# A change to a kernel

A Trainium2 kernel in raw Bass. Each change is traced through the code before it is run; then its result is given, and at the end why.

## The inputs

From the reference program:

~~~python
D_MODEL = 1024
BATCH = 1
SEQ = 512
DEPTH = 2
CHUNK = 64
N_MIXERS = 4
GROUP_W = D_MODEL // N_MIXERS
RET_HEADS = 4
RET_DIM = GROUP_W // RET_HEADS
SWA_Q_HEADS = 4
SWA_KV_HEADS = 2
SWA_DIM = GROUP_W // SWA_Q_HEADS
SWA_WINDOW = 128
SWA_PREV_CHUNKS = SWA_WINDOW // CHUNK - 1
MLA_HEADS = 4
MLA_NOPE = GROUP_W // MLA_HEADS
MLA_ROPE = MLA_NOPE // 2
MLA_V = GROUP_W // MLA_HEADS
MLA_Q_RANK = 3 * GROUP_W // 4
MLA_KV_RANK = GROUP_W // 2
QBLOCK = 128
S5_GROUP_CH = 16
S5_GROUPS = GROUP_W // S5_GROUP_CH
S5_STATE = 64
XA_HEADS = 4
XA_DIM = D_MODEL // XA_HEADS
MEM_TOKENS = 256
PEER_HEADS = 8
PEER_NKEYS = 128
PEER_EXPERTS = PEER_NKEYS * PEER_NKEYS
PEER_TOPK = 16
PEER_HALF = 128
PEER_BLOCK = 128
ROPE_THETA = 10000.0
EPS = 1e-6
NEG = -1e30
RET_COLS = 4 * RET_HEADS * RET_DIM
SWA_COLS = SWA_Q_HEADS * SWA_DIM + 2 * SWA_KV_HEADS * SWA_DIM
MLA_COLS = MLA_Q_RANK + MLA_KV_RANK + MLA_ROPE
S5_COLS = GROUP_W
N_IN = RET_COLS + SWA_COLS + MLA_COLS + S5_COLS
~~~

The reference program's inputs, by name, type and shape:

~~~text
x: float32 [1, 512, 1024]
mem: float32 [1, 256, 1024]
positions: int32 [1, 512]
g_mix: float32 [2, 1024]
w_in: float32 [2, 1024, 2144]
swa_sinks: float32 [2, 4]
swa_gq: float32 [2, 64]
swa_gk: float32 [2, 64]
mla_g_cq: float32 [2, 192]
mla_g_ckv: float32 [2, 128]
mla_w_uq: float32 [2, 192, 384]
mla_w_ukv: float32 [2, 128, 512]
mla_gq: float32 [2, 96]
mla_gk: float32 [2, 96]
s5_a_re: float32 [2, 16, 64]
s5_a_im: float32 [2, 16, 64]
s5_log_dt: float32 [2, 16]
s5_b_re: float32 [2, 16, 64, 16]
s5_b_im: float32 [2, 16, 64, 16]
s5_c_re: float32 [2, 16, 16, 64]
s5_c_im: float32 [2, 16, 16, 64]
s5_d: float32 [2, 256]
s5_w_glu: float32 [2, 256, 512]
g_out: float32 [2, 1024]
w_out: float32 [2, 1024, 1024]
g_xa: float32 [2, 1024]
g_mem: float32 [2, 1024]
xa_wq: float32 [2, 1024, 1024]
xa_wk: float32 [2, 1024, 1024]
xa_wv: float32 [2, 1024, 1024]
xa_wo: float32 [2, 1024, 1024]
xa_gq: float32 [2, 256]
xa_gk: float32 [2, 256]
g_ffn: float32 [2, 1024]
peer_wq: float32 [2, 1024, 2048]
peer_keys: float32 [2, 8, 2, 128, 128]
peer_u: float32 [2, 16384, 1024]
peer_v: float32 [2, 16384, 1024]
~~~

## The kernel

This version passes the check below. Parts that the changes do not touch are left out, as marked.

~~~python
import math
import numpy as np
import concourse.bass as bass
from concourse import mybir
from contextlib import ExitStack
F32 = mybir.dt.float32
I32 = mybir.dt.int32
U32 = mybir.dt.uint32
F32R = mybir.dt.float32r
ALU = mybir.AluOpType
ACT = mybir.ActivationFunctionType
AX = mybir.AxisListType
P = 128
DM = 1024
SEQ = 512
# ... lines 16 to 21 left out
NH = 4
# ... lines 23 to 30 left out
TWO_PI = 2 * math.pi
# ... lines 32 to 36 left out
class Tally:
    def __init__(self):
        self.n = 0
    def one(self):
        self.n += 1
        return 1
def bcast(ap, axis, n):
    v = ap.unsqueeze(axis)
    shape = list(v.shape)
    shape[axis] = n
    return v.to_broadcast(shape)
# ... lines 48 to 51 left out
    def at(self, name):
        v = self.i[name][bass.ds(self.layer, 1)]
        axes = " ".join("abcde"[:len(v.shape) - 1])
        rest = axes[2:]
        return v.rearrange(f"o {axes} -> (o a) {rest}") if rest else v.rearrange("o a -> (o a)")
    def section_ends(self):
        self.nc.all_engine_barrier(sems_to_clear=self.all_sems)
def reduce_angle(e, done, tl, ang, turns_i, turns_f, red):
    c1 = 6.28125
    c2 = round((TWO_PI - c1) * 2.0 ** 21) / 2.0 ** 21
# ... lines 62 to 68 left out
    e.scalar_tensor_tensor(out=red, in0=turns_f, scalar=-c1, in1=ang, op0=ALU.mult, op1=ALU.add).then_inc(done, tl.one())
    e.wait_ge(done, tl.n)
    e.scalar_tensor_tensor(out=red, in0=turns_f, scalar=-c2, in1=red, op0=ALU.mult, op1=ALU.add).then_inc(done, tl.one())
# ... lines 72 to 83 left out
def rotate(e, done, tl, o1, o2, x1, x2, c, s, t1, t2):
# ... lines 85 to 87 left out
    e.tensor_tensor(o1, t1, t2, ALU.subtract).then_inc(done, tl.one())
# ... lines 89 to 106 left out
def norm_vector(e, done, tl, tiles, gains, xn, ss, ms, rs, squares_ready, to_root, rooted, rows_ready, loads=()):
# ... lines 108 to 132 left out
def high_part(e, n, k, dst, pe_jobs, highs):
    e.wait_ge(pe_jobs, n + 1)
    e.activation(dst, k.bank[n % 8][:, :].rearrange("p (k t) -> p k t", k=4), ACT.Copy).then_inc(highs, 1)
def low_part(e, n, k, high, dst, highs, count, freed):
    e.wait_ge(highs, count)
    e.tensor_tensor(dst, k.bank[n % 8][:, :].rearrange("p (k t) -> p k t", k=4), high.bitcast(F32), ALU.subtract).then_inc(freed, 1)
def quarter(a, t, half):
    return a[:, half * 4:half * 4 + 4, t * P:(t + 1) * P]
class Stream:
    RAW, SPLIT = 4, 4
    def __init__(self, k, name, ctx, sems, blocks):
# ... lines 144 to 147 left out
        self.rounded, self.split, self.used = sems[0:3]
        self.loaded = sems[3:3 + self.RAW]
# ... lines 150 to 157 left out
    def round_block(self, e, b, pe_jobs, lo=0, hi=KT):
        width = self.blocks[b][2]
        for i in range(KT * b + lo, KT * b + hi):
# ... lines 161 to 167 left out
            e.activation(self.high[:, i % self.SPLIT, 0:width], self.raw[:, i % self.RAW, 0:width], ACT.Copy).then_inc(self.rounded, 1)
    def low_block(self, e, b):
        width = self.blocks[b][2]
        for i in range(KT * b, KT * (b + 1)):
            e.wait_ge(self.rounded, i + 1)
            e.tensor_tensor(self.low[:, i % self.SPLIT, 0:width], self.raw[:, i % self.RAW, 0:width],
                            self.high[:, i % self.SPLIT, 0:width].bitcast(F32), ALU.subtract).then_inc(self.split, 1)
    def multiply(self, e, b, high, low, columns, owners, freed, pe_jobs):
# ... lines 176 to 178 left out
        for q in range(KT):
            i = KT * b + q
            e.wait_ge(self.split, i + 1)
            for j in range(jobs):
                some = slice(j * P, (j + 1) * P)
                dst = self.k.bank[(first + j) % 8]
                for m, (ours, theirs) in enumerate(((self.high, high), (self.low, high), (self.high, low))):
# ... lines 186 to 194 left out
class Unit:
    def __init__(self, scores, nk, scale, mask, sink, values, width, out):
        self.scores, self.nk, self.scale, self.mask, self.sink = scores, nk, scale, mask, sink
# ... lines 198 to 205 left out
def attend_job(units, s, kind):
    n = 0
    for q in range(s + 1):
        for k, there in enumerate((q < len(units), T_LAG <= q < len(units) + T_LAG, q >= O_LAG)):
# ... lines 210 to 233 left out
def attend_vector(e, k, units, base, owners, done, tl, pe_jobs, vector_freed, s_ring, m, negm, sums, rsum, esink,
                  s_ready, p_ready, sink_ready):
    for s in range(len(units) + O_LAG):
        if s < len(units):
# ... lines 238 to 243 left out
            if u.mask is None:
                e.tensor_scalar(dst, src, u.scale, None, ALU.mult).then_inc(vector_freed, 1)
            else:
                e.scalar_tensor_tensor(out=dst, in0=src, scalar=u.scale, in1=u.mask, op0=ALU.mult, op1=ALU.add).then_inc(vector_freed, 1)
# ... lines 248 to 269 left out
def attend_scalar(e, k, units, base, pe_jobs, scalar_freed, s_ring, p_ring, pt_ring, negm, sums, esink,
                  s_ready, p_ready, sink_ready):
    for s in range(len(units) + T_LAG):
# ... lines 273 to 281 left out
                         accum_out=sums[:, s:s + 1]).then_inc(p_ready, 1)
        old = s - T_LAG
        if old >= 0:
            u, n = units[old], base + attend_job(units, s, 1)
            e.wait_ge(pe_jobs, n + 1)
            if old >= RING:
# ... lines 288 to 297 stand in the diff
    with ExitStack() as c:
        g = k.sb("g_mix", [P, DM], ctx=c)
        xn = k.sb("xn", [P, TT, DM], ctx=c)
        hh, hl = (k.sb(n, [P, KT, SEQ], F32R, ctx=c) for n in ("m_hh", "m_hl"))
        ss, ms, rs = (k.sb(n, [P, 8], ctx=c) for n in ("ss", "ms", "rs"))
        w_in = k.at("w_in").rearrange("(k p) n -> p k n", p=P)
# ... lines 304 to 319 stand in the diff
                e.activation(dt[:, :], dt[:, :], ACT.Exp).then_inc(dt_ready, 1)
                e.wait_ge(adt_ready, 1)
                e.activation(s5.mag[:, :], adt[:, :], ACT.Exp).then_inc(exp_ready, 1)
                e.wait_ge(angle_ready, 1)
                e.activation(s5.sn[:, :], red[:, :], ACT.Sin).then_inc(sine_ready, 1)
                e.activation(s5.cs[:, :], cred[:, :], ACT.Sin).then_inc(sine_ready, 1)
                norm_scalar(e, [k.x_sb[:, t, :] for t in range(TT)], q1[:, 0:4, :].rearrange("p a b -> p (a b)"),
# ... lines 327 to 332 left out
                for b, (col, width) in enumerate(blocks):
                    if b + 1 < len(blocks):
                        stream.round_block(e, b + 1, pe_jobs)
                    for t in range(TT if b < 4 else 2):
                        n = 8 + 4 * b + t
                        e.wait_ge(pe_jobs, n + 1)
                        dst = z[:, t, col:col + width] if b < 4 else uT[:, t, :]
                        e.activation(dst, k.bank[n % 8][:, 0:dst.shape[1]], ACT.Copy).then_inc(scalar_freed, 1)
            @block.vector
            def _(e):
                tl = Tally()
                done = vec
# ... lines 345 to 365 left out
                e.tensor_tensor(nr[:, :], s5.mag[:, :], s5.cs[:, :], ALU.mult).then_inc(done, tl.one())
                e.tensor_tensor(th[:, :], s5.mag[:, :], s5.sn[:, :], ALU.mult).then_inc(done, tl.one())
# ... lines 368 to 374 left out
                e.wait_ge(done, tl.n)
                e.tensor_tensor(s5.zr[:, :], t1[:, :], den[:, :], ALU.mult).then_inc(done, tl.one())
                e.wait_ge(done, tl.n)
                e.tensor_tensor(t1[:, :], th[:, :], are[:, :], ALU.mult).then_inc(done, tl.one())
                e.tensor_tensor(t2[:, :], nr[:, :], aim[:, :], ALU.mult).then_inc(done, tl.one())
                e.wait_ge(done, tl.n)
# ... lines 381 to 386 stand in the diff
            def _(e):
                tl = Tally()
                E = s5.E
                e.memset(E[:, 0, :, 0:1], 1.0).then_inc(pool, tl.one())
                e.memset(E[:, 1, :, 0:1], 0.0).then_inc(pool, tl.one())
                e.wait_ge(sine_ready, 2)
                e.tensor_copy(pw[:, 0, :], s5.cs[:, :]).then_inc(pool, tl.one())
                e.tensor_copy(pw[:, 1, :], s5.sn[:, :]).then_inc(pool, tl.one())
# ... lines 395 to 397 left out
                while n < SEQ:
                    pr, pi = (bcast(pw[:, at + x, :], 2, n) for x in range(2))
                    a, b = q1[:, :, 0:n], q2[:, :, 0:n]
                    er, ei = E[:, 0, :, 0:n], E[:, 1, :, 0:n]
                    for dst, u, v, op in ((0, pr, pi, ALU.subtract), (1, pi, pr, ALU.add)):
                        e.tensor_tensor(a, er, u, ALU.mult).then_inc(pool, tl.one())
                        e.tensor_tensor(b, ei, v, ALU.mult).then_inc(pool, tl.one())
# ... lines 405 to 407 left out
                    if 2 * n < SEQ:
                        r, m = pw[:, at, :], pw[:, at + 1, :]
                        a, b = q1[:, 0, 0:8], q2[:, 0, 0:8]
# ... lines 411 to 413 left out
                        e.wait_ge(pool, tl.n)
                        e.tensor_tensor(pw[:, nxt, :], a, b, ALU.subtract).then_inc(pool, tl.one())
                        e.wait_ge(pool, tl.n)
                        e.tensor_tensor(a, r, m, ALU.mult).then_inc(pool, tl.one())
                        e.wait_ge(pool, tl.n)
                        e.tensor_tensor(pw[:, nxt + 1, :], a, a, ALU.add).then_inc(pool, tl.one())
# ... lines 420 to 425 stand in the diff
                    t, half = n // 2, n % 2
                    e.wait_ge(rows_ready, t + 1)
                    transpose_job(e, k.bank[n], [xn[:, t, (half * 4 + q) * P:(half * 4 + q + 1) * P] for q in range(4)],
                                  k.ident[:, :], pe_jobs)
                e.wait_ge(vector_freed, 8)
                for b in range(len(blocks)):
                    stream.multiply(e, b, hh, hl, b == 4, owners, freed, pe_jobs)
# ... lines 433 to 478 stand in the diff
                e.wait_ge(bu_read, 8)
                for t in range(TT):
# ... lines 481 to 517 stand in the diff
                    e.scalar_tensor_tensor(out=a1[:, :] if q else a2[:, :], in0=uT[:, q, :], scalar=d[:, q:q + 1],
                                           in1=k.bank[6 + q][:, :], op0=ALU.mult, op1=ALU.add).then_inc(d_ready, 1)
                for t in range(TT):
                    e.wait_ge(sig_ready, t + 1)
# ... lines 522 to 552 stand in the diff
                for t in range(TT):
                    e.wait_ge(pe_jobs, 16 + t + 1)
                    e.activation(sig[:, t, :], k.bank[t][:, GW:2 * GW], ACT.Sigmoid).then_inc(sig_ready, 1)
        k.section_ends()
def retention(k, z, y):
    nc = k.nc
    m_loaded, pe_jobs, vec, rows_ready, vector_freed, scalar_freed, silu_ready, to_root, rooted = k.sems[:9]
    owners = ["A"] * 8 + ["V"] * 16 + ["A"] * 4
    freed = {"V": vector_freed, "A": scalar_freed}
    widths = [SEQ - P * j for j in range(TT)]
    starts = [sum(widths[:j]) for j in range(TT)]
    with ExitStack() as c:
        rot = k.sb("r_rot", [P, TT, 8, HD], ctx=c)
        t1, t2 = (k.sb(n, [P, TT, 8, HD // 2], ctx=c) for n in ("r_t1", "r_t2"))
        rT = k.sb("r_T", [HD, 8, SEQ], ctx=c)
        mask = k.sb("r_mask", [P, NH, SEQ], ctx=c)
# ... lines 569 to 572 left out
        with nc.Block() as block:
# ... lines 574 to 577 left out
            def _(e):
                tl = Tally()
                done = vec
                for t in range(TT):
                    qk = z[:, t, 0:512].rearrange("p (h two d) -> p h two d", h=8, two=2)
                    o_ = rot[:, t, :, :].rearrange("p h (two d) -> p h two d", two=2)
                    cos, sin = bcast(k.cos[:, t, :], 1, 8), bcast(k.sin[:, t, :], 1, 8)
# ... lines 585 to 598 left out
                e.tensor_tensor(cen[:, :, :], o[:, :, :], bcast(mu[:, :], 2, HD), ALU.subtract).then_inc(done, tl.one())
# ... lines 600 to 608 left out
                e.tensor_tensor(sq[:, :, :], cen[:, :, :], bcast(rs[:, :], 2, HD), ALU.mult).then_inc(done, tl.one())
# ... lines 610 to 614 left out
            def _(e):
                e.activation(sg[:, :, :], z[:, :, C_RG:C_RG + GW], ACT.Silu).then_inc(silu_ready, 1)
                for n in range(8):
                    e.wait_ge(pe_jobs, n + 1)
                    e.activation(rT[:, n, :], k.bank[n % 8][0:HD, :], ACT.Copy).then_inc(scalar_freed, 1)
                for n in range(24, 28):
                    e.wait_ge(pe_jobs, n + 1)
                    t = n - 24
                    e.activation(o[:, t * NH:(t + 1) * NH, :], k.bank[n % 8][:, 0:GW].rearrange("p (h d) -> p h d", h=NH),
                                 ACT.Copy).then_inc(scalar_freed, 1)
# ... lines 625 to 627 left out
            def _(e):
# ... lines 629 to 631 left out
                for n in range(8, 24):
# ... lines 633 to 635 left out
                    matmul_job(e, k.bank[n % 8][:, 0:widths[j]],
                               [(rT[:, 4 + h, j * P:(j + 1) * P], rT[:, h, j * P:SEQ])], pe_jobs)
# ... lines 638 to 648 left out
def window_and_latent(k, z, y):
    nc = k.nc
    p_loaded, pe_jobs, vec, win_ready, lat_ready, vector_freed, scalar_freed, to_root, rooted, full_ready, \
        s_ready, p_ready, sink_ready, w_loaded, pool, squares_made, win_root, hrs_ready, keys_ready = k.sems[:19]
# ... lines 653 to 655 left out
    with ExitStack() as c:
        def sb(name, shape, dt=F32):
            return k.sb("a_" + name, shape, dt, ctx=c)
        gw, gq, gk = sb("gw", [P, NW * HD]), sb("gq", [P, MD]), sb("gk", [P, MD])
        gcq, gckv, sinks = sb("gcq", [P, 2]), sb("gckv", [P, 1]), sb("sinks", [P, NH])
        mask_w, mask_m = sb("mask_w", [P, 2 * P]), sb("mask_m", [P, SEQ])
# ... lines 662 to 667 left out
        latT = sb("latT", [P, 3, SEQ])
        mq, kf = sb("mq", [P, TT, NH, MD]), sb("kf", [P, TT, NH, MD])
        kv = sb("kv", [P, TT, 512])
        wT, mT = sb("wT", [HD, NW, SEQ]), sb("mT", [MD, 2 * NH, SEQ])
# ... lines 672 to 675 left out
        s_ring, p_ring, pt_ring = (sb(n, [P, RING, SEQ]) for n in ("sr", "pr", "ptr"))
# ... lines 677 to 688 left out
        for t in range(TT):
            for h in range(NH):
                units.append(Unit(
                    [(mT[:, h, t * P:(t + 1) * P], mT[:, NH + h, 0:(t + 1) * P])], t + 1, MD ** -0.5,
                    mask_m[:, SEQ - (t + 1) * P:SEQ], None,
# ... lines 694 to 700 left out
        def finish_heads(e, done, tl, x, t, gain, ta, tb):
            half = ROPE // 2
            e.tensor_tensor(x[:, t, :, :], x[:, t, :, :], bcast(gain, 1, NH), ALU.mult).then_inc(done, tl.one())
            e.wait_ge(done, tl.n)
            x1, x2 = x[:, t, :, HD:HD + half], x[:, t, :, HD + half:MD]
            cc, ss = (bcast(f[:, t, :].rearrange("p (d two) -> p d two", two=2)[:, :, 0], 1, NH) for f in (k.cos, k.sin))
# ... lines 707 to 710 left out
            e.tensor_tensor(x1, a, b, ALU.subtract).then_inc(done, tl.one())
            e.tensor_tensor(x2, c_, d, ALU.add).then_inc(done, tl.one())
            e.wait_ge(done, tl.n)
        def keys_of(e, done, tl, t, ta, tb):
            rk = hrs[:, 4 * TT + 4 * t:4 * TT + 4 * t + 4]
            e.tensor_tensor(kf[:, t, :, 0:HD], kn[:, t, :, 0, :], bcast(rk, 2, HD), ALU.mult).then_inc(done, tl.one())
            e.tensor_tensor(kf[:, t, :, HD:MD], bcast(z[:, t, C_KR:], 1, NH), bcast(rk, 2, ROPE), ALU.mult).then_inc(done, tl.one())
            e.wait_ge(done, tl.n)
            finish_heads(e, done, tl, kf, t, gk[:, :], ta, tb)
        with nc.Block() as block:
# ... lines 721 to 754 left out
            def _(e):
# ... lines 756 to 799 left out
                e.tensor_tensor(hst[:, 16:32].rearrange("p (t h) -> p t h", t=TT), hst[:, 16:32].rearrange("p (t h) -> p t h", t=TT),
                                bcast(kst[:, :], 2, NH), ALU.add).then_inc(done, tl.one())
# ... lines 802 to 806 left out
                for t in range(TT):
                    e.tensor_tensor(mq[:, t, :, :], mq[:, t, :, :], bcast(hrs[:, 4 * t:4 * t + 4], 2, MD), ALU.mult).then_inc(done, tl.one())
# ... lines 809 to 816 left out
            def _(e):
# ... lines 818 to 821 left out
                for n in range(3, 11):
                    e.wait_ge(pe_jobs, n + 1)
                    t = (n - 3) // 2
                    if n % 2:
                        e.activation(mq[:, t, :, :], k.bank[n % 8][:, 0:NH * MD].rearrange("p (h d) -> p h d", h=NH),
                                     ACT.Copy).then_inc(scalar_freed, 1)
                    else:
                        e.activation(kv[:, t, :], k.bank[n % 8][:, :], ACT.Copy).then_inc(scalar_freed, 1)
                e.wait_ge(to_root, 3)
                e.activation(hst[:, :], hst[:, :], ACT.Sqrt).then_inc(rooted, 1)
                for n in range(11, 17):
                    e.wait_ge(pe_jobs, n + 1)
                    e.activation(wT[:, n - 11, :], k.bank[n % 8][0:HD, :], ACT.Copy).then_inc(scalar_freed, 1)
                for n in range(17, 25):
                    e.wait_ge(pe_jobs, n + 1)
                    e.activation(mT[:, n - 17, :], k.bank[n % 8][0:MD, :], ACT.Copy).then_inc(scalar_freed, 1)
# ... lines 838 to 871 left out
def mix_out(k, y):
    nc = k.nc
    g_loaded, squares_ready, to_root, rooted, rows_ready, pe_jobs, vector_freed, vec, highs = k.sems[:9]
# ... lines 875 to 877 left out
    with ExitStack() as c:
# ... lines 879 to 884 left out
        stream = Stream(k, "o_w", c, k.sems[9:16], [(w_out, b * 512, 512, 8 + 4 * b, 4) for b in range(2)])
        yv = y[:, :, :, :].rearrange("p t m d -> p (t m) d")
        with nc.Block() as block:
# ... lines 888 to 913 left out
            def _(e):
                tl = Tally()
                e.wait_ge(g_loaded, 16)
                for t in range(TT + 1):
# ... lines 918 to 921 left out
                    if t:
                        at = slice(4 * t - 4, 4 * t)
                        e.wait_ge(rooted, t)
                        e.reciprocal(rs[:, at], ms[:, at]).then_inc(vec, tl.one())
                        e.wait_ge(vec, tl.n)
# ... lines 927 to 948 left out
def cross_attention(k):
    nc = k.nc
    g_loaded, mem_loaded, squares_ready, to_root, rooted, rows_ready, pe_jobs, vector_freed, scalar_freed, vec, \
        s_ready, p_ready, sink_ready, q_root, q_rooted, heads_ready, highs = k.sems[:17]
# ... lines 953 to 961 left out
    with ExitStack() as c:
        def sb(name, shape, dt=F32):
            return k.sb("x_" + name, shape, dt, ctx=c)
# ... lines 965 to 990 left out
        stream = Stream(k, "x_w", c, k.sems[17:24],
                        [(k.at(("xa_wq", "xa_wk", "xa_wv", "xa_wo")[b // 2]).rearrange("(k p) n -> p k n", p=P), b % 2 * 512, 512,
                          firsts[b], MT if 2 <= b < 6 else TT) for b in range(8)])
        with nc.Block() as block:
# ... lines 995 to 1006 left out
            def _(e):
# ... lines 1008 to 1012 left out
                for b in range(6):
# ... lines 1014 to 1019 left out
                    for t in range(MT if b >= 2 else TT):
# ... lines 1021 to 1023 left out
                        e.activation(dst, k.bank[n % 8][:, :], ACT.Copy).then_inc(scalar_freed, 1)
# ... lines 1025 to 1034 left out
            def _(e):
# ... lines 1036 to 1051 left out
                def head_norm(tok, tiles, at, count):
# ... lines 1053 to 1056 left out
                    for t in range(tiles):
                        v = tok[:, t, :].rearrange("p (h d) -> p h d", h=NH)
                        e.tensor_tensor(v, v, bcast(qr[:, at + NH * t:at + NH * (t + 1)], 2, XD), ALU.mult).then_inc(heads_ready, 1)
# ... lines 1060 to 1069 left out
                for n in range(NH):
                    e.wait_ge(pe_jobs, k_heads + n + 1)
                    e.tensor_tensor(kT[:, n, :, :], k.bank[(k_heads + n) % 8][:, :].rearrange("p (a n) -> p a n", a=2),
                                    bcast(gk[:, :], 2, MEM), ALU.mult).then_inc(vector_freed, 1)
# ... lines 1074 to 1121 left out
def peer_scores(k, hh_, hl_, scores):
    nc = k.nc
    g_loaded, k_loaded, squares_ready, to_root, rooted, rows_ready, pe_jobs, vector_freed, scalar_freed, vec, \
        highs, s_stored = k.sems[:12]
# ... lines 1126 to 1128 left out
    with ExitStack() as c:
# ... lines 1130 to 1135 left out
        stream = Stream(k, "p_w", c, k.sems[12:19], [(wq, b * 512, 512, 8 + 4 * b, 4) for b in range(4)])
# ... lines 1137 to 1139 left out
        with nc.Block() as block:
# ... lines 1141 to 1150 left out
            def _(e):
# ... lines 1152 to 1156 left out
                for n in range(8, 40):
# ... lines 1158 to 1160 left out
                    if n < 24:
                        e.activation(qT[:, n - 8, :], k.bank[n % 8][:, :], ACT.Copy).then_inc(scalar_freed, 1)
                    else:
                        t, four = (n - 24) // 4, (n - 24) % 4
                        e.activation(s_all[:, t, 4 * four:4 * four + 4, :],
                                     k.bank[n % 8][:, :].rearrange("p (h n) -> p h n", h=4), ACT.Copy).then_inc(scalar_freed, 1)
# ... lines 1167 to 1198 left out
def peer_route(k, hh_, hl_, scores, gates, acts):
# ... lines 1200 to 1212 left out
    s_loaded, vec, exped, sel_ready, sel_moved, oh_ready, turned, g_done, staged, step, u_round, u_split, \
        a_done, gelu_done = k.sems[:14]
    low_ready, second_ready, held, high_staged = k.sems[22:26]
    u_loaded, stored, a_stored = k.sems[14:16], k.sems[16:18], k.sems[18:18 + A_SLOTS]
    with ExitStack() as c:
        def sb(name, shape, dt=F32):
            return k.sb("t_" + name, shape, dt, ctx=c)
# ... lines 1220 to 1243 left out
        with nc.Block() as block:
# ... lines 1245 to 1265 left out
            def _(e):
                def round_u(t, n):
                    e.wait_ge(u_loaded[n % 2], (t * (CHUNKS // 2) + n // 2 + 1) * 16)
                    e.wait_ge(a_done, t * CHUNKS + n + 1)
                    e.activation(uh[:, n % 2, :, :], u[:, n % 2, :, :], ACT.Copy).then_inc(u_round, 1)
# ... lines 1271 to 1287 left out
                def tile(t, last):
                    for n in range(EXP_AT):
                        gelu(t, n, last)
                    e.wait_ge(vec, t + 1)
# ... lines 1292 to 1296 left out
                    e.activation(selT[:, :, :], k.bank[2][:, 0:3 * P].rearrange("p (a t) -> p a t", a=3), ACT.Copy).then_inc(sel_moved, 1)
                    gelu(t, LEAD - 1, last)
                    for q in range(JOBS):
                        if q % (JOBS // 2) == 0:
                            e.wait_ge(stored[q // (JOBS // 2)], (t + 1) * (16 * PIECES))
                        e.wait_ge(g_done, t * JOBS + q + 1 + 2)
                        for pair in range(2):
                            at = SET * q % HALF + 2 * pair
                            e.activation(stage[SET * q // HALF][:, :, at:at + 2], g_part(q, pair, 0), ACT.Copy).then_inc(high_staged, 1)
# ... lines 1306 to 1328 left out
            def _(e):
                def tile(t):
                    for n in range(CHUNKS):
                        e.wait_ge(u_round, t * CHUNKS + n + 1)
                        e.wait_ge(a_done, t * CHUNKS + n + 1)
                        e.tensor_tensor(ul[:, n % 2, :, :], u[:, n % 2, :, :], uh[:, n % 2, :, :].bitcast(F32), ALU.subtract).then_inc(u_split, 1)
                        for q in range(JOBS):
                            if q * STEPS // KT == n - LEAD:
                                e.wait_ge(second_ready, t * JOBS + q + 1)
                                e.tensor_tensor(oh_second[:, q % 2, :, 1, :], second[:, q % 2, :, :],
                                                bcast(gate_lo[:, SET * q:SET * (q + 1)], 2, NKEY), ALU.mult).then_inc(low_ready, 1)
# ... lines 1340 to 1343 left out
            def _(e):
                N_STEPS = 170
                def tile(t):
# ... lines 1347 to 1368 left out
                    for h in range(PH):
                        e.tensor_tensor(cand[:, h, :].rearrange("p (a b) -> p a b", a=TOPK), bcast(best[:, 2 * h, :], 2, TOPK),
                                        bcast(best[:, 2 * h + 1, :], 1, TOPK), ALU.add).then_inc(step, tl.one())
# ... lines 1372 to 1387 left out
                    e.tensor_tensor(ex[:, :, :], top[:, :, :], top[:, :, 0:1].to_broadcast([P, PH, TOPK]), ALU.subtract).then_inc(vec, 1)
# ... lines 1389 to 1396 left out
                    for part in range(2):
                        for h in range(PH):
                            e.tensor_tensor(hot[:, h, :, :], bcast(col[:, part, h * TOPK:(h + 1) * TOPK], 2, TOPK),
                                            bcast(k.iota[:, 0:TOPK], 1, TOPK), ALU.is_equal).then_inc(step, tl.one())
# ... lines 1401 to 1418 left out
                    e.tensor_tensor(gate_lo[:, :], selT[:, 2, :], gate_hi[:, :].bitcast(F32), ALU.subtract).then_inc(step, tl.one())
# ... lines 1420 to 1426 left out
                    for q in range(JOBS):
                        s, some = q % 2, slice(SET * q, SET * (q + 1))
                        keys = bcast(k.iota[:, :], 1, SET)
                        e.wait_ge(g_done, t * JOBS + q + 1)
                        e.tensor_tensor(second[:, s, :, :], keys, bcast(selT[:, 1, some], 2, NKEY), ALU.is_equal).then_inc(second_ready, 1)
                        e.tensor_tensor(oh_first[:, s, :, :], keys, bcast(selT[:, 0, some], 2, NKEY), ALU.is_equal).then_inc(oh_ready, 1)
                        e.wait_ge(second_ready, t * JOBS + q + 1)
                        e.tensor_tensor(oh_second[:, s, :, 0, :], second[:, s, :, :], bcast(gate_hi[:, some].bitcast(F32), 2, NKEY),
# ... lines 1435 to 1444 left out
            def _(e):
                def experts(t, n, lo, hi):
# ... lines 1447 to 1449 left out
                    for q in range(lo, hi):
                        for m, (a, b) in enumerate(((uh, hh_), (uh, hl_), (ul, hh_))):
# ... lines 1452 to 1455 left out
                def tile(t):
# ... lines 1457 to 1463 left out
                    for q in range(JOBS):
# ... lines 1465 to 1470 left out
                        mm.then_inc(g_done, 1)
# ... lines 1472 to 1476 left out
                e.sem_inc(g_done, 2)
# ... lines 1478 to 1481 left out
def peer_out(k, gates, acts):
# ... lines 1483 to 1487 left out
    o_done, o_added, v_round, v_split, gated, act_round, act_split = k.sems[:7]
    v_loaded, a_loaded, g_loaded = k.sems[7:9], k.sems[9:13], k.sems[13:17]
    with ExitStack() as c:
        def sb(name, shape, dt=F32):
            return k.sb("e_" + name, shape, dt, ctx=c)
        v = sb("v", [P, V_SLOTS, DM])
        vh, vl = sb("vh", [P, BODY, DM], F32R), sb("vl", [P, BODY, DM], F32R)
        a, g = sb("a", [P, A_SLOTS, SEQ]), sb("g", [P, A_SLOTS, SEQ])
        ah, al = sb("ah", [P, BODY, SEQ], F32R), sb("al", [P, BODY, SEQ], F32R)
        vt = k.at("peer_v").rearrange("(a c) d -> a c d", c=NKEY)
        tiles = [(t, half) for t in range(TT) for half in range(2)]
        with nc.Block() as block:
# ... lines 1500 to 1512 left out
            def _(e):
                with e.Fori(0, TURNS) as turn:
                    for n in range(BODY):
# ... lines 1516 to 1518 left out
                        e.activation(vh[:, n, :], v[:, n % V_SLOTS, :], ACT.Copy).then_inc(v_round, 1)
                        e.wait_ge(gated, turn * BODY + n + 1)
                        e.activation(ah[:, n, :], a[:, n % A_SLOTS, :], ACT.Copy).then_inc(act_round, 1)
            @block.gpsimd
            def _(e):
                e.sem_inc(v_split, V_SLOTS)
                with e.Fori(0, TURNS) as turn:
                    for n in range(BODY):
                        e.wait_ge(o_done, turn * 16 + 8 * (n // GROUP) + 8)
                        e.wait_ge(v_round, turn * BODY + n + 1)
                        e.tensor_tensor(vl[:, n, :], v[:, n % V_SLOTS, :], vh[:, n, :].bitcast(F32), ALU.subtract).then_inc(v_split, 1)
            @block.vector
            def _(e):
# ... lines 1532 to 1536 left out
                def low(turn, n):
                    s = n % A_SLOTS
                    e.wait_ge(act_round, turn * BODY + n + 1)
                    e.tensor_tensor(al[:, n % BODY, :], a[:, s, :], ah[:, n % BODY, :].bitcast(F32), ALU.subtract).then_inc(act_split, 1)
# ... lines 1541 to 1567 left out
            def _(e):
                e.sem_inc(o_done, 16)
                with e.Fori(0, TURNS) as turn:
                    for grp in range(2):
                        for n, (t, half) in enumerate(tiles):
                            e.wait_ge(o_added, turn * 16 + 8 * grp + n + 1)
                            for q in range(GROUP):
# ... lines 1575 to 1578 left out
                                for m, (l, r) in enumerate(((ah, vh), (ah, vl), (al, vh))):
                                    mm = e.matmul(k.bank[n][:, :], l[:, c, t * P:(t + 1) * P], r[:, c, half * 512:(half + 1) * 512],
                                                  start=(q == 0 and m == 0), stop=(q == GROUP - 1 and m == 2))
                            mm.then_inc(o_done, 1)
        k.section_ends()
def trunk(nc, i, out, scratch, debug=None):
    outer = ExitStack()
    with outer:
        k = Shared(nc, i)
        def sb(name, shape, dt=F32, ctx=outer):
# ... lines 1589 to 1595 stand in the diff
        k.iota = sb("iota", [P, P])
        k.cos = sb("cos", [P, TT, HD // 2])
        k.sin = sb("sin", [P, TT, HD // 2])
        with ExitStack() as c:
            pos = sb("pos", [P, TT], I32, c)
            posf = sb("posf", [P, TT], F32, c)
            inv = sb("inv", [P, HD // 2], F32, c)
            ang, red, tf = (sb(n, [P, TT, HD // 2], F32, c) for n in ("ang", "red", "tf"))
            ti = sb("ti", [P, TT, HD // 2], I32, c)
            loaded, vec, angles, sines = k.sems[0:4]
            with nc.Block() as block:
# ... lines 1607 to 1615 left out
                def _(e):
                    tl = Tally()
                    e.wait_ge(loaded, 80)
                    e.tensor_copy(posf[:, :], pos[:, :]).then_inc(vec, tl.one())
                    e.wait_ge(vec, tl.n)
                    e.tensor_tensor(ang[:, :, :], bcast(posf[:, :], 2, HD // 2), bcast(inv[:, :], 1, TT), ALU.mult).then_inc(vec, tl.one())
                    e.wait_ge(vec, tl.n)
                    reduce_angle(e, vec, tl, ang[:, :, :], ti[:, :, :], tf[:, :, :], red[:, :, :])
                    half_pi_minus_abs(e, vec, tl, red[:, :, :], tf[:, :, :])
# ... lines 1625 to 1631 left out
        def dump(n):
            if debug is None:
                return
            with nc.Block() as block:
                @block.sync
                def _(e):
                    e.dma_start(debug[n][bass.ds(k.layer, 1)].rearrange("o (t p) d -> p (o t) d", p=P), k.x_sb[:, :, :]).then_inc(k.sems[0], 16)
                    e.wait_ge(k.sems[0], 16)
            k.section_ends()
        with nc.Fori(0, DEPTH) as layer:
            k.layer = layer
            with ExitStack() as c:
                z = sb("z", [P, TT, Z_TOK], F32, c)
                y = sb("y", [P, TT, 4, GW], F32, c)
                with ExitStack() as c2:
# ... lines 1647 to 1654 stand in the diff
                mix_out(k, y)
            dump(0)
            cross_attention(k)
            dump(1)
            with ExitStack() as c:
                hh_, hl_ = (sb(n, [P, KT, SEQ], F32R, c) for n in ("h_high", "h_low"))
# ... lines 1661 to 1663 left out
        with nc.Block() as block:
            @block.sync
            def _(e):
                stored = k.sems[0]
                e.dma_start(out[0].rearrange("(t p) d -> p t d", p=P), k.x_sb[:, :, :]).then_inc(stored, 16)
                e.wait_ge(stored, 16)
def scratch_of(nc):
    return {n: nc.dram_tensor(n, shape, F32).ap() for n, shape in
            (("scores", (TT, P, 2 * PH, NKEY)), ("gates", (NKEY, NKEY, SEQ)), ("acts", (NKEY, P, SEQ)))}
def constants():
    f = np.float32
    i, j = np.arange(SEQ)[None, :], np.arange(P)[:, None]
# ... lines 1676 to 1680 left out
    q, key = np.arange(P)[:, None] // CHUNK, np.arange(SEQ)[None, :] // CHUNK
    causal = np.where(key <= q + (SEQ - P) // CHUNK, 0.0, NEG)
# ... lines 1683 to 1690 left out
def lay_out(a):
# ... lines 1692 to 1699 left out
    for part, (bp, cp) in enumerate(((a["s5_b_re"], a["s5_c_re"]), (a["s5_b_im"], a["s5_c_im"]))):
        for g in range(16):
            ch, st, j = slice(g % 8 * 16, g % 8 * 16 + 16), slice(g % 2 * 64, g % 2 * 64 + 64), g // 2
            b[:, ch, part, j, st] = bp[:, g].transpose(0, 2, 1)
            c[:, st, part, j, ch] = cp[:, g].transpose(0, 2, 1)
    gcq = np.zeros((DEPTH, 2 * P), np.float32)
    gcq[:, :Q_RANK] = a["mla_g_cq"]
    out = {
        "x": a["x"], "mem": a["mem"], "positions": a["positions"].reshape(TT, P).T,
        "s5_are": states(a["s5_a_re"]), "s5_aim": states(a["s5_a_im"]),
        "s5_ldt": states(np.broadcast_to(a["s5_log_dt"][:, :, None], (DEPTH, 16, 64))), "s5_b": b, "s5_c": c,
# ... lines 1711 to 1720 left out
def kernel(**inputs):
# ... lines 1722 to 1726 left out
    out = nc.dram_tensor("out_x", (1, SEQ, DM), F32, kind="ExternalOutput").ap()
# ... lines 1728 to 1730 left out
~~~

## The check

Each version is built for the chip and then run in the instruction-level simulator with its race detector on. The run must end, and the outputs must be finite and agree with the reference within bounds. A version can fail by a data race, a semaphore race, a deadlock, NaN or inf, wrong values, a read of memory that it has not written, or a refusal by the build. The simulator fills memory that was never written with NaN and refuses most reads of bytes that still belong to an earlier tile.

## Change 1, to the kernel above

~~~diff
--- before.py
+++ after.py
@@ -288,10 +288,11 @@
                 e.wait_ge(pe_jobs, base + attend_job(units, old - RING + O_LAG, 2) + 1)
             w = u.nk * P
             e.activation(pt_ring[:, old % RING, 0:w], k.bank[n % 8][:, 0:w], ACT.Copy).then_inc(scalar_freed, 1)
-def projection(k, z, uT, s5):
+def projection(k, z, y, uT, s5):
     nc, i = k.nc, k.i
     squares_ready, to_root, rooted, rows_ready, pe_jobs, vector_freed, scalar_freed, g_loaded, \
         par_loaded, vec, dt_ready, exp_ready, adt_ready, angle_ready, sine_ready, unit_ready, pool, highs = k.sems[:18]
+    z_ready, cb_loaded = k.sems[25:27]
     owners = ["V"] * 8 + ["A"] * 18
     freed = {"V": vector_freed, "A": scalar_freed}
     blocks = Z_BLOCKS + [(Z_TOK, GW)]
@@ -304,16 +305,20 @@
         stream = Stream(k, "m_w", c, k.sems[18:25], [(w_in, col, n, 8 + 4 * b, 4 if b < 4 else 2) for b, (col, n) in enumerate(blocks)])
         are, aim, dt, adt, th, red, cred, den, nr, t1, t2 = (k.sb("s5_" + n, [P, 8], ctx=c) for n in
                                                             ("are", "aim", "dt", "adt", "th", "red", "cred", "den", "nr", "t1", "t2"))
+        nzr, nzi = (k.sb("s5_" + n, [P, 8], ctx=c) for n in ("nzr", "nzi"))
         ti = k.sb("s5_ti", [P, 8], I32, ctx=c)
         pw = k.sb("s5_pw", [P, 4, 8], ctx=c)
-        q1, q2 = (k.sb(n, [P, 8, SEQ // 2], ctx=c) for n in ("s5_q1", "s5_q2"))
+        q1, q2 = (y[:, 2 * n:2 * n + 2, :, :].rearrange("p t m d -> p (t m) d") for n in range(2))
         with nc.Block() as block:
             @block.sync
             def _(e):
                 for name, dst in (("s5_are", are), ("s5_aim", aim), ("s5_ldt", dt)):
                     e.dma_start(dst[:, :], k.at(name)).then_inc(par_loaded, 16)
                 e.dma_start(g[:, :], k.at("g_mix")).then_inc(g_loaded, 16)
+                e.dma_start(s5.cc[:, :, :, :], k.at("s5_c")).then_inc(cb_loaded, 16)
+                e.dma_start(s5.b[:, :, :, :], k.at("s5_b")).then_inc(cb_loaded, 16)
                 stream.load(e)
+                e.wait_ge(cb_loaded, 32)
             @block.scalar
             def _(e):
                 e.wait_ge(par_loaded, 48)
@@ -381,6 +386,9 @@
                 e.tensor_tensor(t1[:, :], t1[:, :], t2[:, :], ALU.subtract).then_inc(done, tl.one())
                 e.wait_ge(done, tl.n)
                 e.tensor_tensor(s5.zi[:, :], t1[:, :], den[:, :], ALU.mult).then_inc(done, tl.one())
+                e.wait_ge(done, tl.n)
+                e.tensor_scalar(nzr[:, :], s5.zr[:, :], -1.0, None, ALU.mult).then_inc(z_ready, 1)
+                e.tensor_scalar(nzi[:, :], s5.zi[:, :], -1.0, None, ALU.mult).then_inc(z_ready, 1)
                 for b in range(1, len(blocks)):
                     stream.low_block(e, b)
             @block.gpsimd
@@ -420,6 +428,20 @@
                         e.wait_ge(pool, tl.n)
                         at = nxt
                     n *= 2
+                e.wait_ge(z_ready, 2)
+                e.wait_ge(cb_loaded, 32)
+                c1, c2 = q1[:, :, 0:P], q2[:, :, 0:P]
+                cr, ci = s5.cc[:, 0, :, :], s5.cc[:, 1, :, :]
+                e.tensor_tensor(c1, cr, bcast(s5.zr[:, :], 2, P), ALU.mult).then_inc(pool, tl.one())
+                e.tensor_tensor(c2, ci, bcast(s5.zi[:, :], 2, P), ALU.mult).then_inc(pool, tl.one())
+                e.wait_ge(pool, tl.n)
+                e.tensor_tensor(s5.cz[:, 0, :, :], c1, c2, ALU.subtract).then_inc(pool, tl.one())
+                e.tensor_tensor(s5.cz[:, 1, :, :], c2, c1, ALU.subtract).then_inc(pool, tl.one())
+                e.wait_ge(pool, tl.n)
+                e.tensor_tensor(c1, cr, bcast(nzi[:, :], 2, P), ALU.mult).then_inc(pool, tl.one())
+                e.tensor_tensor(c2, ci, bcast(nzr[:, :], 2, P), ALU.mult).then_inc(pool, tl.one())
+                e.wait_ge(pool, tl.n)
+                e.tensor_tensor(s5.cz[:, 2, :, :], c1, c2, ALU.add).then_inc(pool, tl.one())
             @block.tensor
             def _(e):
                 for n in range(8):
@@ -433,46 +455,38 @@
         k.section_ends()
 def s5_scan(k, uT, y, s5):
     nc = k.nc
-    b_loaded, c_loaded, o_loaded, pe_jobs, vec, w_done, h_ready, bu_read, pool, c_ready, d_ready, gelu_ready, \
-        sig_ready, y_done, g_done, cz_summed = k.sems[:16]
+    o_loaded, pe_jobs, vec, w_done, bu_read, d_ready, gelu_ready, sig_ready, y_done, g_done = k.sems[:10]
     with ExitStack() as c:
-        b = k.sb("s5_b", [P, 2, 8, P], ctx=c)
-        cc = k.sb("s5_c", [P, 2, 8, P], ctx=c)
-        cz = k.sb("s5_cz", [P, 2, 8, P], ctx=c)
-        q1, q2 = (k.sb(n, [P, 8, P], ctx=c) for n in ("s5_cq1", "s5_cq2"))
         d = k.sb("s5_d", [P, 2], ctx=c)
         wg = k.sb("s5_wg", [P, 2, 512], ctx=c)
-        a1, a2, a3, a4 = (k.sb(n, [P, SEQ], ctx=c) for n in ("s5_a1", "s5_a2", "s5_a3", "s5_a4"))
+        a1, a2 = (k.sb(n, [P, SEQ], ctx=c) for n in ("s5_a1", "s5_a2"))
         pr = k.sb("s5_p", [P, 2, 4, SEQ], ctx=c)
-        wr, gr, hr = (k.sb(n, [P, 2, 2, SEQ], ctx=c) for n in ("s5_w", "s5_g", "s5_h"))
+        gr = k.sb("s5_g", [P, 2, 2, SEQ], ctx=c)
         yg = k.sb("s5_yg", [P, 2, SEQ], ctx=c)
         sig = k.sb("s5_sig", [P, TT, GW], ctx=c)
+        w_re, w_im = k.bank[4], k.bank[5]
         with nc.Block() as block:
             @block.sync
             def _(e):
-                e.dma_start(b[:, :, :, :], k.at("s5_b")).then_inc(b_loaded, 16)
-                e.dma_start(cc[:, :, :, :], k.at("s5_c")).then_inc(c_loaded, 16)
                 e.dma_start(d[:, :], k.at("s5_d")).then_inc(o_loaded, 16)
                 e.dma_start(wg[:, :, :], k.at("s5_w_glu").rearrange("(k p) n -> p k n", p=P)).then_inc(o_loaded, 16)
             @block.tensor
             def _(e):
                 def input_of(j):
-                    if j >= 3:
-                        e.wait_ge(bu_read, j - 2)
+                    if j >= 2:
+                        e.wait_ge(bu_read, j - 1)
                     for part in range(2):
-                        e.matmul(k.bank[2 * (j % 3) + part][:, :], b[:, part, j, :], uT[:, j // 4, :],
+                        e.matmul(k.bank[2 * (j % 2) + part][:, :], s5.b[:, part, j, :], uT[:, j // 4, :],
                                  start=True, stop=True).then_inc(pe_jobs, 1)
-                e.wait_ge(b_loaded, 16)
                 input_of(0)
                 input_of(1)
-                e.wait_ge(c_ready, 1)
                 for j in range(8):
                     if j + 2 < 8:
                         input_of(j + 2)
-                    e.wait_ge(h_ready, 2 * j + 2)
-                    for part in range(2):
-                        m = e.matmul(k.bank[6 + j // 4][:, :], cz[:, part, j, :], hr[:, j % 2, part, :],
-                                     start=(j % 4 == 0 and part == 0), stop=(j % 4 == 3 and part == 1))
+                    for n, part in enumerate((0, 1, 2, 2)):
+                        e.wait_ge(g_done, 4 * j + n + 1)
+                        m = e.matmul(k.bank[6 + j // 4][:, :], s5.cz[:, part, j, :], pr[:, j % 2, n, :],
+                                     start=(j % 4 == 0 and n == 0), stop=(j % 4 == 3 and n == 3))
                     m.then_inc(y_done, 1)
                 e.wait_ge(gelu_ready, 2)
                 e.wait_ge(o_loaded, 32)
@@ -481,37 +495,30 @@
                     matmul_job(e, k.bank[t][:, :], [(yg[:, q, t * P:(t + 1) * P], wg[:, q, :]) for q in range(2)], pe_jobs)
             @block.vector
             def _(e):
-                LAG = 1
                 tl = Tally()
                 done = vec
-                def sums_of(j):
-                    e.wait_ge(g_done, 4 * j + 4)
-                    if j >= 2:
-                        e.wait_ge(y_done, j - 1)
-                    for part, op in enumerate((ALU.subtract, ALU.add)):
-                        e.tensor_tensor(hr[:, j % 2, part, :], pr[:, j % 2, 2 * part, :], pr[:, j % 2, 2 * part + 1, :], op)\
-                         .then_inc(h_ready, 1)
                 for j in range(8):
                     e.wait_ge(pe_jobs, 2 * j + 2)
-                    br, bi = (k.bank[2 * (j % 3) + part][:, :] for part in range(2))
+                    br, bi = (k.bank[2 * (j % 2) + part][:, :] for part in range(2))
                     er, ei = s5.E[:, 0, j, :], s5.E[:, 1, j, :]
-                    for out, a, b in ((a1, br, er), (a2, bi, ei), (a3, bi, er), (a4, br, ei)):
-                        m = e.tensor_tensor(out[:, :], a, b, ALU.mult)
-                        m.then_inc(done, tl.one())
+                    e.tensor_tensor(a1[:, :], br, er, ALU.mult).then_inc(done, tl.one())
+                    e.tensor_tensor(a2[:, :], bi, er, ALU.mult).then_inc(done, tl.one())
+                    if j:
+                        e.wait_ge(w_done, 2 * j)
+                    e.tensor_tensor(w_re[:, :], bi, ei, ALU.mult).then_inc(done, tl.one())
+                    e.tensor_tensor(w_im[:, :], br, ei, ALU.mult).then_inc(bu_read, 1)
                     e.wait_ge(done, tl.n)
-                    e.tensor_tensor(wr[:, j % 2, 0, :], a1[:, :], a2[:, :], ALU.add).then_inc(done, tl.one())
-                    e.tensor_tensor(wr[:, j % 2, 1, :], a3[:, :], a4[:, :], ALU.subtract).then_inc(bu_read, 1)
-                    e.wait_ge(done, tl.n)
+                    e.tensor_tensor(w_re[:, :], a1[:, :], w_re[:, :], ALU.add).then_inc(done, tl.one())
                     e.wait_ge(bu_read, j + 1)
+                    e.tensor_tensor(w_im[:, :], a2[:, :], w_im[:, :], ALU.subtract).then_inc(done, tl.one())
                     if j >= 2:
                         e.wait_ge(g_done, 4 * (j - 1))
-                    for part in range(2):
+                    e.wait_ge(done, tl.n - 1)
+                    for part, w in enumerate((w_re, w_im)):
+                        if part:
+                            e.wait_ge(done, tl.n)
                         e.tensor_tensor_scan(gr[:, j % 2, part, :], s5.mag[:, j:j + 1].to_broadcast([P, SEQ]),
-                                             wr[:, j % 2, part, :], 0.0, ALU.mult, ALU.add).then_inc(w_done, 1)
-                    if j >= LAG:
-                        sums_of(j - LAG)
-                for j in range(8 - LAG, 8):
-                    sums_of(j)
+                                             w[:, :], 0.0, ALU.mult, ALU.add).then_inc(w_done, 1)
                 e.wait_ge(o_loaded, 32)
                 for q in range(2):
                     e.wait_ge(y_done, 4 * q + 4)
@@ -522,31 +529,16 @@
                     e.tensor_tensor(y[:, t, 3, :], k.bank[t][:, 0:GW], sig[:, t, :], ALU.mult).then_inc(done, tl.one())
             @block.gpsimd
             def _(e):
-                tl = Tally()
-                e.wait_ge(c_loaded, 16)
-                zr, zi = bcast(s5.zr[:, :], 2, P), bcast(s5.zi[:, :], 2, P)
-                cr, ci = cc[:, 0, :, :], cc[:, 1, :, :]
-                e.tensor_tensor(q1[:, :, :], cr, zr, ALU.mult).then_inc(pool, tl.one())
-                e.tensor_tensor(q2[:, :, :], ci, zi, ALU.mult).then_inc(pool, tl.one())
-                e.wait_ge(pool, tl.n)
-                e.tensor_tensor(cz[:, 0, :, :], q1[:, :, :], q2[:, :, :], ALU.subtract).then_inc(pool, tl.one())
-                e.wait_ge(pool, tl.n)
-                e.tensor_tensor(q1[:, :, :], cr, zi, ALU.mult).then_inc(pool, tl.one())
-                e.tensor_tensor(q2[:, :, :], ci, zr, ALU.mult).then_inc(pool, tl.one())
-                e.wait_ge(pool, tl.n)
-                e.tensor_tensor(q1[:, :, :], q1[:, :, :], q2[:, :, :], ALU.add).then_inc(cz_summed, 1)
                 for j in range(8):
                     er, ei = s5.E[:, 0, j, :], s5.E[:, 1, j, :]
                     g_re, g_im = gr[:, j % 2, 0, :], gr[:, j % 2, 1, :]
-                    e.wait_ge(w_done, 2 * j + 2)
                     if j >= 2:
-                        e.wait_ge(h_ready, 2 * (j - 1))
+                        e.wait_ge(y_done, j - 1)
                     for n, (a, b) in enumerate(((g_re, er), (g_im, ei), (g_re, ei), (g_im, er))):
+                        e.wait_ge(w_done, 2 * j + 1 + n % 2)
                         e.tensor_tensor(pr[:, j % 2, n, :], a, b, ALU.mult).then_inc(g_done, 1)
             @block.scalar
             def _(e):
-                e.wait_ge(cz_summed, 1)
-                e.activation(cz[:, 1, :, :], q1[:, :, :], ACT.Copy, scale=-1.0).then_inc(c_ready, 1)
                 for q in range(2):
                     e.wait_ge(d_ready, q + 1)
                     e.activation(yg[:, q, :], a1[:, :] if q else a2[:, :], ACT.Gelu_apprx_tanh).then_inc(gelu_ready, 1)
@@ -1589,7 +1581,7 @@
             return ctx.enter_context(nc.sbuf_tensor(name, shape, dt))
         k.sb = sb
         k.bank = [outer.enter_context(nc.psum_tensor(f"bank{n}", [P, 512], F32)) for n in range(8)]
-        k.sems = [outer.enter_context(nc.semaphore(f"s{n}")) for n in range(26)]
+        k.sems = [outer.enter_context(nc.semaphore(f"s{n}")) for n in range(40)]
         k.all_sems = range(k.sems[0].num, k.sems[-1].num + 1)
         k.x_sb = sb("x_sb", [P, TT, DM])
         k.ident = sb("ident", [P, P])
@@ -1647,8 +1639,10 @@
                     s5 = Shared(nc, i)
                     uT = sb("uT", [P, 2, SEQ], F32, c2)
                     s5.E = sb("s5_E", [P, 2, 8, SEQ], F32, c2)
+                    s5.b, s5.cc = (sb("s5_" + n, [P, 2, 8, P], F32, c2) for n in ("b", "cc"))
+                    s5.cz = sb("s5_cz", [P, 3, 8, P], F32, c2)
                     s5.mag, s5.cs, s5.sn, s5.zr, s5.zi = (sb("s5_" + n, [P, 8], F32, c2) for n in ("mag", "cs", "sn", "zr", "zi"))
-                    projection(k, z, uT, s5)
+                    projection(k, z, y, uT, s5)
                     s5_scan(k, uT, y, s5)
                 retention(k, z, y)
                 window_and_latent(k, z, y)
~~~

### Trace

1. Hunks in order.
 - `projection` gains `y` and takes `z_ready, cb_loaded = k.sems[25:27]`.
 - Tiles `nzr`, `nzi` appear. `q1`, `q2` become views of `y`. Sync loads `s5.cc` and `s5.b` on `cb_loaded`.
 - Vector writes `nzr`, `nzi` on `z_ready`.
 - GpSimd forms `s5.cz[:, 0..2]` with scratch `c1`, `c2` in `q1`, `q2`.
 - `s5_scan`: ten semaphores, fewer tiles, `w_re`/`w_im` in PSUM banks 4/5, input banks 0–3.
 - PE contracts the four `pr` products directly. Vector keeps sums in PSUM. GpSimd waits per part. ScalarE loses the negation.
 - `trunk`: 40 semaphores, and `s5.b`, `s5.cc`, `s5.cz` in `c2`.

2. Semaphores. `Stream` takes `sems[0:3]` plus `RAW` = 4, so `k.sems[18:25]` covers 18–24, and 25 and 26 are free. `all_sems` is rebuilt from the longer list. The Trainium skill gives 256 per core, and 40 is far under that. In `s5_scan` ten names meet `k.sems[:10]`.

3. The view. `y` is [P, 4, 4, 256]; `y[:, 0:2]` merged gives [P, 8, 256], the old shape of `q1`. The merge is legal, since the t stride is 4·256. Does anything need `y` during `projection`? The printed ScalarE copies go to `z` and `uT`; `y[:, t, 3, :]` is written only in `s5_scan`, after `section_ends`. Readers of the previous layer ended in earlier sections. `norm_scalar` still receives 4·256 = 1024 elements of scratch. Its order against GpSimd lies in lines 395–397 and 327–332, left out, and the change does not alter it.

4. Space in `projection`, bytes per partition.
 - Global: `x_sb` 16384, `ident`, `iota`, `cos`, `sin` 2048, together 18432.
 - Layer: Z_TOK = 1024+512+352 = 1888, so `z` 30208; `y` 16384; `uT` 4096; `E` 32768; new `b`, `cc`, `cz` 8192+8192+12288 = 28672.
 - Section: `g` 4096, `xn` 16384, `hh`/`hl` 32768. `Stream`, at four slots of 512 for raw, high and low (allocation left out), 24576.
 - [P, 8]-class tiles: 160+96+352+64+32+128 = 832.
 - Sum 209216. The Trainium skill's SBUF page gives about 208 KiB usable. That leaves about 3,600 bytes. `s5_scan` holds 130560 of global and layer tiles plus about 41 KB.

5. Loads. Who writes `s5.b` before PE reads it without a wait? Sync waits `cb_loaded` 32 inside `projection`, the full total of two DMAs, and `section_ends` follows. GpSimd also waits 32 before reading `cc`. No intermediate count is used, so sharing one semaphore is harmless.

6. `nzr`, `nzi`. Vector waits `done, tl.n` after `s5.zi`, then scales both by -1 with one `z_ready` increment each. GpSimd waits 2, which also puts `zr` and `zi` before its reads. The vector work depends on nothing GpSimd does after that wait, so no cycle forms.

7. GpSimd preparation. `c1`, `c2` are written, `pool` waited, `cz0 = c1-c2` and `cz1 = c2-c1` written, `pool` waited, then `c1`, `c2` rewritten, waited and added into `cz2`. Before the first `c1` write, the last `E` product (n = 256) reads `a` and `b`; its wait would be in lines 405–407, left out. The printed loop already rewrites `a` for the second `dst` across those same lines. All operands are SBUF fp32 and each core stays on its own partitions.

8. Algebra. cz0 = cr·zr − ci·zi, cz1 = −cz0, cz2 = −cr·zi − ci·zr. The old output was cz0·(p0−p1) − (cr·zi+ci·zr)·(p2+p3). New parts `(0, 1, 2, 2)` against n = 0..3 give cz0·p0 − cz0·p1 + cz2·p2 + cz2·p3, which is the same.

9. Vector arithmetic. Old: w_re = br·er + bi·ei, w_im = bi·er − br·ei. New: a1 = br·er, a2 = bi·er, bank 4 = bi·ei, bank 5 = br·ei, then a1 + bank 4 and a2 − bank 5. The values agree. Does any instruction take two PSUM tensors, which the PSUM page says reads zeros for the second? `bi, ei`, `a1, w_re` and the scan's `mag, w` each take one. Writes are fp32, so legal.

10. Vector counts. In trip 0, `done` gains a1, a2 and w_re (3), and the wait at 3 covers them. The sum into w_re makes 4. The wait `bu_read` 1 covers the w_im product, and the subtraction makes 5. The first scan waits 4, the second 5. Could the subtraction meet 4 before the w_re sum? Both are Vector instructions on a strict FIFO, and a pipe flush separates them, so 4 is the sum. Trip 1 waits `w_done` 2 before rewriting banks 4/5. a1 was read by the add already waited for, and a2 by the subtraction waited for before scan 1. Trip 7 waits `w_done` 14 and behaves alike.

11. Bank reuse. PE's `input_of(2)` rewrites banks 0/1 after `bu_read` 1. That increment sits on the fourth product, while a1, a2 and w_re also read those banks and only the later `done` wait names them. Can the third read still be running? The Trainium skill's Vector page says the next op does not start until the pipe empties, so three earlier reads are finished when the fourth completes. The stale-data warning there concerns writes read back, and those carry waits. `input_of(7)` waits `bu_read` 6, trip 5's, using banks 2/3. Banks 4–5 are touched by Vector alone and 6–7 by PE until `y_done`, so no collision.

12. GpSimd. n even waits `w_done` 2j+1 for g_re, n odd 2j+2 for g_im, matching the pairs. `pr` slot j%2 at j = 2 waits `y_done` 1, where PE finished reading trip 0. `gr` at j = 2 waits `g_done` 4, trip 0's four products; at j = 7, 24 covers trips 0–5.

13. PE. For j = 0 it waits `g_done` 1, 2, 3, 4 in turn; for j = 7, 29..32. Bank 6 starts at j = 0, n = 0 and stops at j = 3, n = 3; the input matmuls between use other banks, so `first_mm` does not clear its bits. Circular wait? PE trip j needs products j, those need scans j, and those need inputs j, issued in PE trip j−2. Scans j need `g_done` only for j−2, and products j need `y_done` only for j−2. All point backwards.

14. Tail. `wait_ge(bu_read, 8)` meets a total of 8 and guards banks 0–3 for the final jobs; `pe_jobs` is still 16 before them, matching `16 + t + 1`. The `d_ready` outputs overwrite a2 and a1 after their last waited reads. The removed `c_ready`, `h_ready` and `cz_summed` leave no printed waiter.

15. Weighing. No fault follows from the printed lines. The riskiest new access is PE's rewrite of the input banks under `bu_read` alone, closed by Vector order with `e.tensor_tensor(w_im[:, :], br, ei, ALU.mult).then_inc(bu_read, 1)` being the last read. The next is the margin of about 3,600 bytes in `projection`. The forecast is a pass.

Verdict before the run: it passes the check (chance of passing: 82 in 100).

### Result

The version passed the check. It also gave the right result on a Trainium2 chip.

## Why change 1 passed

A near version failed with a data race:

~~~text
RaceCondition: Single-core race (core 0)
WRITE(bank4) without proper synchronization with prior op READ(bank4) which is DVE instruction #108, but this WRITE is only synchronized with DVE instructions through #107.
Prior Instruction I-1630 : DVE TensorScalarPtr wait:S[s2]>=4 out=[dt.float32@s5_g_set:[[2048, 128], [1, 512]]] in=[dt.float32@s5_mag_set:[[8, 128], [0, 512]], 0, dt.float32@bank4_set:[[512, 128], [1, 512]]] op0=AluOpType.mult reverse0=False op1=AluOpType.add reverse1=False apply_transpose=False is_tensor_scalar_addr=False is_scalar_tensor_tensor=True is_tensor_tensor_scan=True negate_second_output=False  update:S[s3]++1
[cut]
~~~

From that version to this one:

~~~diff
--- before.py
+++ after.py
@@ -503,6 +503,8 @@
                     er, ei = s5.E[:, 0, j, :], s5.E[:, 1, j, :]
                     e.tensor_tensor(a1[:, :], br, er, ALU.mult).then_inc(done, tl.one())
+                    e.tensor_tensor(a2[:, :], bi, er, ALU.mult).then_inc(done, tl.one())
+                    if j:
+                        e.wait_ge(w_done, 2 * j)
                     e.tensor_tensor(w_re[:, :], bi, ei, ALU.mult).then_inc(done, tl.one())
-                    e.tensor_tensor(a2[:, :], bi, er, ALU.mult).then_inc(done, tl.one())
                     e.tensor_tensor(w_im[:, :], br, ei, ALU.mult).then_inc(bu_read, 1)
                     e.wait_ge(done, tl.n)
~~~

The risky place is the reuse of `w_re` and `w_im`. They are single PSUM banks, 4 and 5, so each trip of the Vector loop overwrites what the previous trip's scans read. The lines `if j:` and `e.wait_ge(w_done, 2 * j)` stand before both rewrites. Each trip's two scans add 2 to `w_done`, so the wait at trip j is met only when both scans of trip j−1 are complete.

The near version lacks that wait. Its message names a write to bank 4 ordered only through DVE #107, against the scan #108 that reads bank 4. The scan's `S[s2]>=4` and update of `S[s3]` fit trip 0, part 0, with `vec` and `w_done`. The writer is not printed; it is likely trip 1's `bi * ei` product into `w_re`. #107 is likely the `w_im` subtraction, the last instruction waited for.

The deciding rule behind the message: a Vector write needs a wait or an explicit drain that covers an earlier Vector read of the same bytes, and program order alone is not enough. Whether the near version goes wrong on a chip is not run.

Before the change, `wr` had two slots, and `sums_of` waited on `g_done`, so the scans two trips back were finished. That wait left Vector's queue with `sums_of`.

The trace in hindsight. The forecast was right. Step 10 decided it: "Trip 1 waits `w_done` 2 before rewriting banks 4/5" is the line the near version lacks. No conclusion of the trace is false, but the reason that steps 10 and 11 give is too strong: the Vector page adds that a next op that is not held starts earlier, and the near run shows that the race detector does not take Vector order alone as finishing an earlier read. The space sum 209216, the margin of about 3,600, the `done` values 3, 4 and 5, `w_done` 14, `g_done` 24 and the bank cycle all recount. Step 15 ranked the input banks as riskiest, while the near run failed at bank 4. Steps 3 and 7 rest partly on left-out lines, as does the `Stream` allocation in step 4. The pass settles that the build accepts the space and that those orders satisfy the race detector.

To carry over. When a double-buffered SBUF tile becomes a single PSUM bank rewritten every trip, check that a wait on the completion of the last reader stands before the next trip's first write, even when reader and writer share the Vector queue.
